# A change to a kernel

A Trainium2 kernel in Tile. Each change is traced through the code before it is run; then its result is given, and at the end why.

## The inputs

From the reference program:

~~~python
D_MODEL = 1024
BATCH = 1
SEQ = 256
DEPTH = 2
GRID_W = 64
CTX_LEN = 256
ATT_HEADS = 8
ATT_HEAD_DIM = 64
ATT_QK_DIM = ATT_HEADS * 2 * ATT_HEAD_DIM
ATT_V_DIM = ATT_HEADS * 2 * ATT_HEAD_DIM
Q_BLOCK = 128
ROPE_BASE = 10000.0
ROPE_PAIRS = ATT_HEAD_DIM // 4
SSD_D_INNER = 2 * D_MODEL
SSD_HEAD_DIM = 64
SSD_HEADS = SSD_D_INNER // SSD_HEAD_DIM
SSD_GROUPS = 8
SSD_STATE = 128
SSD_CONV = 5
SSD_CHUNK = 128
SSD_CONV_DIM = SSD_D_INNER + 2 * SSD_GROUPS * SSD_STATE
D_FF = 4 * D_MODEL
N_BRANCH = 2
N_MOD = 6
IN_DIM = 2 * ATT_QK_DIM + ATT_V_DIM + SSD_D_INNER + SSD_CONV_DIM + 2 * SSD_HEADS + N_BRANCH * D_MODEL
kernel_name = 'hybrid_diffattn_ssd_dit_trunk'
~~~

The reference program's inputs, by name, type and shape:

~~~text
x: float32 [1, 256, 1024]
c: float32 [1, 1024]
ctx: float32 [1, 256, 1024]
c_ctx: float32 [1024]
ada_w: float32 [2, 1024, 6144]
ada_b: float32 [2, 6144]
norm_mix_g: float32 [2, 1024]
w_in: float32 [2, 1024, 11328]
conv_w: float32 [2, 5, 4096]
conv_b: float32 [2, 4096]
dt_bias_f: float32 [2, 32]
dt_bias_b: float32 [2, 32]
a_log_f: float32 [2, 32]
a_log_b: float32 [2, 32]
ssd_d: float32 [2, 32]
ssd_norm_g: float32 [2, 2048]
lambda_q1: float32 [2, 64]
lambda_k1: float32 [2, 64]
lambda_q2: float32 [2, 64]
lambda_k2: float32 [2, 64]
attn_subln_g: float32 [2, 128]
w_attn_o: float32 [2, 1024, 1024]
w_ssd_o: float32 [2, 2048, 1024]
w_out: float32 [2, 1024, 1024]
norm_mlp_g: float32 [2, 1024]
w_mlp1: float32 [2, 1024, 4096]
w_mlp2: float32 [2, 4096, 1024]
final_norm_g: float32 [1024]
~~~

## The kernel

This version passes the check below. Parts that the changes do not touch are left out, as marked.

~~~python
import math
from contextlib import ExitStack
import numpy as np
import concourse.bass as bass
import concourse.tile as tile
from concourse import mybir
from concourse._compat import with_exitstack
F32 = mybir.dt.float32
F32R = mybir.dt.float32r
BF16 = mybir.dt.bfloat16
I32 = mybir.dt.int32
AF = mybir.ActivationFunctionType
ALU = mybir.AluOpType
AX = mybir.AxisListType
PSUM = bass.MemoryType.PSUM
DRAM = bass.MemoryType.DRAM
P = 128
D = 1024
KD = D // P
SEQ = 256
TOK = 512
NT = 4
DEPTH = 2
G = 8
HPG = 4
HD = 64
KF = 4
NV = 8 + 8 + 16 + 160 + 32 + 16 + 1 + 48
VB = 272
@with_exitstack
def trunk(ctx, tc, x_in, c_in, ada_w, wt, wb, pv, rows, consts, fin_g, out):
    nc = tc.nc
    V, A, PE, GP = nc.vector, nc.scalar, nc.tensor, nc.gpsimd
    pool = lambda name, bufs=1, **kw: ctx.enter_context(tc.tile_pool(name=name, bufs=bufs, **kw))
# ... lines 35 to 39 left out
    pp = pool("pp", bufs=3, space=PSUM)
    pm = pool("pm", bufs=5, space=PSUM)
    onecol = cp.tile([P, 1], F32, name="onecol")
    V.memset(onecol, 1.0)
    cact_d = dp.tile([P, 2, D], F32, name="cact_d")
    modcs = []
    for l in range(DEPTH):
        modcs.append(cp.tile([P, 48, 2], F32, name=f"modc{l}"))
    def S_tile(i, n=TOK):
        return sp.tile([P, n], F32, tag=f"S{i}", name=f"S{i}")
    def raw_tile(src, n):
        raw = wp.tile([P, n], F32, tag="raw", name="raw", bufs=4)
        nc.sync.dma_start(raw, src)
        return raw
    def load_w(src, n=D, eng=None):
        raw = raw_tile(src, n)
        hi = wp.tile([P, n], F32R, tag="whi", name="whi", bufs=3)
        A.copy(hi, raw)
        lo = wp.tile([P, n], F32R, tag="wlo", name="wlo", bufs=2)
        (eng or GP).tensor_sub(lo, raw, hi.bitcast(F32))
        return hi, lo
    def mm3(ps, w, xs, cols, first=True, last=True):
        hi, lo = w
        c = slice(*cols)
        nk = len(xs)
        for k, (xh, xl) in enumerate(xs):
            ks = slice(k * P, (k + 1) * P)
            PE.matmul(ps[:, c], lhsT=hi[:, ks], rhs=xh[:, c], start=first and k == 0, stop=False)
            PE.matmul(ps[:, c], lhsT=hi[:, ks], rhs=xl[:, c], start=False, stop=False)
            PE.matmul(ps[:, c], lhsT=lo[:, ks], rhs=xh[:, c], start=False, stop=last and k == nk - 1)
    def rsqrt_small(pl, y, x, shp):
        t = pl.tile(shp, F32, tag="nwt", name="nwt", bufs=2)
        V.tensor_scalar(t.bitcast(I32), x.bitcast(I32), 1, None, op0=ALU.logical_shift_right)
        V.tensor_scalar(y.bitcast(I32), t.bitcast(I32), -1.0, float(0x5F3759DF), op0=ALU.mult, op1=ALU.add)
        V.tensor_scalar(x, x, -0.5, None, op0=ALU.mult)
        for _ in range(3):
            V.tensor_mul(t, y, y)
            V.tensor_mul(t, t, x)
            V.scalar_tensor_tensor(out=y, in0=t, scalar=1.5, in1=y, op0=ALU.add, op1=ALU.mult)
    def rstd_bc(pl, parts, T, scale, eps, table=False):
        nt = T // P
        pss = []
        for t in range(nt):
            pss.append(pm.tile([P, 1], F32, tag="m", name="ps_ss"))
        for i, a in enumerate(parts):
            for t in range(nt):
                PE.matmul(pss[t], lhsT=a[:, t * P:(t + 1) * P], rhs=onecol, start=i == 0, stop=i == len(parts) - 1)
        m = pl.tile([P, nt], F32, tag="nm", name="nm", bufs=2)
        y = pl.tile([P, nt], F32, tag="ny", name="ny", bufs=2)
        for t in range(nt):
            V.tensor_scalar(m[:, t:t + 1], pss[t], scale, eps, op0=ALU.mult, op1=ALU.add)
        if table:
            A.activation(m, m, AF.Sqrt)
            V.reciprocal(y, m)
        else:
            rsqrt_small(pl, y, m, [P, nt])
        pb = pm.tile([P, T], F32, tag="m", name="ps_bc")
        for t in range(nt):
            PE.matmul(pb[:, t * P:(t + 1) * P], lhsT=y[:, t:t + 1].to_broadcast([P, P]), rhs=ident,
                      start=True, stop=True)
        return pb
    def sumsq(pl, accs, src, T, f):
        if f == 0:
            A.activation(accs, src, AF.Square)
            return [accs]
        sq = pl.tile([P, T], F32, tag="sq", name="sq", bufs=2)
        A.activation(sq, src, AF.Square)
        if f == KD - 1:
            return [accs, sq]
        V.tensor_add(accs, accs, sq)
        return [accs]
    def ada(pl, ca, l, tiles, streams, split=(), load=None):
        for f in tiles:
            raw = (load or raw_tile)(ada_w[l, f], D)
            for s in streams:
                junk = pl.tile([P, D], BF16, tag="junk", name="junk", bufs=2)
                if f in split:
                    pr = pl.tile([P, D], F32, tag="prod", name="prod", bufs=2)
                    GP.tensor_mul(pr, raw, ca[:, s, :])
                    A.activation(junk, pr, AF.Copy, scale=0.5, accum_out=modcs[l][:, f, s:s + 1])
                else:
                    V.tensor_tensor_reduce(out=junk, in0=raw, in1=ca[:, s, :], scale=0.5, scalar=0.0,
                                           op0=ALU.mult, op1=ALU.add, accum_out=modcs[l][:, f, s:s + 1])
    def ada_bias(l, f0, f1, ns):
        V.tensor_tensor(modcs[l][:, f0:f1, 0:ns], modcs[l][:, f0:f1, 0:ns],
                        pvs[l][:, 241 + f0:241 + f1].unsqueeze(2).to_broadcast([P, f1 - f0, ns]), op=ALU.add)
    def h_tiles():
        hs = []
        for k in range(KD):
            hi = hp.tile([P, TOK], F32R, tag=f"hh{k}", name=f"hh{k}")
            lo = hp.tile([P, TOK], F32R, tag=f"hl{k}", name=f"hl{k}")
            hs.append((hi, lo))
        return hs
    def make_h(pl, hs, xs, rb, aff, bof, s):
        a, b = s * SEQ, s * SEQ + SEQ
        for k in range(KD):
            t = pl.tile([P, SEQ], F32, tag="ht", name="ht", bufs=4)
            V.tensor_mul(t, xs[k][:, a:b], rb)
            V.tensor_scalar(t, t, aff[:, k, s:s + 1], bof[:, k, s:s + 1], op0=ALU.mult, op1=ALU.add)
            hi, lo = hs[k]
            A.copy(hi[:, a:b], t)
            GP.tensor_sub(lo[:, a:b], t, hi[:, a:b].bitcast(F32))
    npool = ctx.enter_context(tc.tile_pool(name="np", bufs=1))
    cst = cp.tile([P, 8 * P + 544], F32, name="cst")
    ident, Um, Lm, SLm, SUm, ones = (cst[:, i * P:(i + 1) * P] for i in range(6))
    Uc, Lc = cst[:, 6 * P + 544:7 * P + 544], cst[:, 7 * P + 544:8 * P + 544]
    cos = cst[:, 6 * P:6 * P + 256]
    sin = cst[:, 6 * P + 256:6 * P + 512]
    ind = cst[:, 6 * P + 512:6 * P + 544]
    pvs = []
    for l in range(DEPTH):
        pvs.append(cp.tile([P, NV], F32, name=f"pv{l}"))
    fing = cp.tile([P, KD], F32, name="fing")
    def load_consts():
        nc.sync.dma_start(cst, consts)
        for l in range(DEPTH):
            nc.sync.dma_start(pvs[l], pv[l])
        nc.sync.dma_start(fing, fin_g)
    parts = []
    with tc.tile_pool(name="t0", bufs=1) as t0:
        cact = t0.tile([P, 2, D], F32, name="cact")
        nc.sync.dma_start(cact, c_in)
        for s in range(2):
            ct = t0.tile([P, D], F32, tag="ct", name="ct", bufs=2)
            A.activation(ct, cact[:, s, :], AF.Tanh, scale=0.5)
            V.scalar_tensor_tensor(out=cact[:, s, :], in0=ct, scalar=1.0, in1=cact[:, s, :], op0=ALU.add, op1=ALU.mult)
        def early_raw(src, n):
            raw = t0.tile([P, n], F32, tag="eraw", name="eraw", bufs=11)
            nc.sync.dma_start(raw, src)
            return raw
        xs = []
        for f in range(16):
            ada(t0, cact, 0, (f,), (0, 1), split=(0, 2, 5, 7, 10, 12), load=early_raw)
            if 3 <= f < 11:
                k = f - 3
                t = S_tile(k)
                nc.sync.dma_start(t, x_in[:, k, :])
                xs.append(t)
                sq = t0.tile([P, TOK], F32, tag="sq", name="sq", bufs=8)
                A.activation(sq, t, AF.Square)
                parts.append(sq)
            if f == 12:
                load_consts()
                rb = rstd_bc(t0, parts, TOK, 1.0 / D, 1e-6)
                rbs2 = [rb[:, 0:SEQ], rb[:, SEQ:TOK]]
        nc.sync.dma_start(cact_d, cact)
    x_spill = [x_in[:, k, :] for k in range(KD)]
    for l in range(DEPTH):
        full = l < DEPTH - 1
        T = TOK if full else SEQ
        ntq = T // P
        chunks = (2, 3, 0, 1) if full else (0, 1)
        lam_init = 0.8 - 0.6 * math.exp(-0.3 * l)
        widx = [0]
        cnt = [0]
        def alt(n=2):
            cnt[0] += 1
            return V if not full and cnt[0] % n == 0 else GP
        def next_w(eng=None):
            i = widx[0]
            widx[0] += 1
            return load_w(wt[l, i], eng=eng)
        lay = ExitStack()
        lp = lay.enter_context(tc.tile_pool(name=f"lp{l}", bufs=1))
        pvl = pvs[l]
        nmg, nlg, sng = pvl[:, 0:8], pvl[:, 8:16], pvl[:, 16:32]
        cw, cb, dch, subg = pvl[:, 32:192], pvl[:, 192:224], pvl[:, 224:240], pvl[:, 240:241]
        modc = modcs[l]
        if l == 0:
            ada_bias(l, 0, 16, 2)
        aff1 = lp.tile([P, KD, 2], F32, name="aff1")
        V.scalar_tensor_tensor(out=aff1, in0=modc[:, 8:16, :], scalar=1.0,
                               in1=nmg.unsqueeze(2).to_broadcast([P, KD, 2]), op0=ALU.add, op1=ALU.mult)
        with tc.tile_pool(name=f"t1{l}", bufs=1) as t1:
            hs = h_tiles()
            for s in range(2):
                make_h(t1, hs, xs, rbs2[s], aff1, modc[:, 0:8, :], s)
        if l > 0:
            x_spill = []
            for k in range(KD):
                d = dp.tile([P, T], F32, tag=f"xd{k}", name=f"xd{k}")
                nc.sync.dma_start(d, xs[k][:, :T])
                x_spill.append(d)
        ph = ExitStack()
        wk = ph.enter_context(tc.tile_pool(name=f"wk{l}", bufs=1))
        def tmp(tag="th", bufs=2, n=TOK):
            return wk.tile([P, n], F32, tag=tag, name=tag, bufs=bufs)
        rowt = tmp("es", 4)[:, 0:384]
        nc.sync.dma_start(rowt, rows[l])
        lamp = tmp("es", 4)[:, 0:128].rearrange("p (a c) -> p a c", a=2)
        rl = rowt[:, 128:384].rearrange("p (a b c) -> p a b c", a=2, b=2)
        V.tensor_mul(lamp, rl[:, :, 0, :], rl[:, :, 1, :])
        lams = wk.tile([P, 2], F32, name="lams")
        V.tensor_reduce(lams, lamp, axis=AX.X, op=ALU.add)
        A.activation(lams, lams, AF.Exp)
        neglam = wk.tile([P, 1], F32, name="neglam")
        V.scalar_tensor_tensor(out=neglam, in0=lams[:, 1:2], scalar=-lam_init, in1=lams[:, 0:1],
                               op0=ALU.add, op1=ALU.subtract)
        subs = wk.tile([P, 1], F32, name="subs")
        V.tensor_scalar(subs, subg, 1.0 - lam_init, None, op0=ALU.mult)
        u = tmp("yz", 2)[:, :NT * 64].rearrange("p (t h) -> p t h", t=NT)
        vt = [[None, None] for _ in range(NT)]
        KP = ((0, 3), (3, 6), (6, 8))
        order = [(j, (0, 1, 2, 3)) for j in range(4)]
        if l:
            order = [(0, (0, 1)), (1, (0, 1)), (0, (2, 3)), (1, (2, 3))] + order[2:]
        for j, toks_ in order:
            psv = {}
            for t in toks_:
                if t % 2 == 0:
                    ps = pp.tile([P, TOK], F32, tag="pp", name="ps_v")
                else:
                    ps = pm.tile([P, TOK], F32, tag="m", name="ps_v2")
                psv[t] = ps
            for a, b in KP:
                o = j * KD * VB + a * VB
                hi, lo = load_w(wb[l, :, o:o + (b - a) * VB], n=(b - a) * VB, eng=alt())
                for t in toks_:
                    for k in range(a, b):
                        xh, xl = hs[k]
                        r = slice((k - a) * VB, (k - a + 1) * VB)
                        ts_ = slice(t * P, (t + 1) * P)
                        ps = psv[t]
                        PE.matmul(ps[:, :VB], lhsT=xh[:, ts_], rhs=hi[:, r], start=k == 0, stop=False)
                        PE.matmul(ps[:, :VB], lhsT=xl[:, ts_], rhs=hi[:, r], start=False, stop=False)
                        PE.matmul(ps[:, :VB], lhsT=xh[:, ts_], rhs=lo[:, r], start=False, stop=k == KD - 1)
            for t in toks_:
                ps = psv[t]
                if j == 0:
# ... lines 269 to 271 left out
                for half in range(2):
                    if vt[t][half] is None:
                        vt[t][half] = S_tile(2 * t + half)
                    a, b = max(lo_c, half * 512), min(hi_c, half * 512 + 512)
                    if a < b:
                        A.copy(vt[t][half][:, a - half * 512:b - half * 512], ps[:, a - c0:b - c0])
        def t256(tag, bufs):
            return tmp(tag, bufs)[:, :NT * 64].rearrange("p (t h) -> p t h", t=NT)
        dt = t256("aT", 2)
        e = t256("th", 2)
        s2 = t256("yz", 2)
        V.scalar_tensor_tensor(out=e, in0=u, scalar=-1.0, in1=u, op0=ALU.mult, op1=ALU.max)
        A.activation(e, e, AF.Exp, scale=-1.0)
        V.tensor_scalar(s2, e, 2.0, None, op0=ALU.add)
        V.reciprocal(s2, s2)
        V.tensor_mul(e, e, s2)
        V.tensor_mul(s2, e, e)
        V.tensor_scalar(dt, s2, 1.0 / 17.0, 1.0 / 15.0, op0=ALU.mult, op1=ALU.add)
        for q in (13, 11, 9, 7, 5, 3, 1):
            V.tensor_mul(dt, dt, s2)
            V.tensor_scalar(dt, dt, 1.0 / q, None, op0=ALU.add)
        V.tensor_scalar(u, u, 0.0, None, op0=ALU.max)
        V.tensor_scalar(e, e, 2.0, None, op0=ALU.mult)
        V.tensor_mul(dt, dt, e)
        V.tensor_add(dt, dt, u)
        ea = wk.tile([P, 64], F32, name="ea")
        A.activation(ea, rowt[:, 64:128], AF.Exp)
        V.tensor_scalar(ea, ea, -1.0, None, op0=ALU.mult)
        dta = t256("aT", 2)
        V.tensor_mul(dta, dt, ea.unsqueeze(1).to_broadcast([P, NT, 64]))
        ecs = wk.tile([P, NT, 64], F32, name="ecs")
        wst = wk.tile([P, NT, 64], F32, name="wst")
        cdec = wk.tile([P, NT, 64], F32, name="cdec")
        for dst, mf, mb in ((ecs, Um, Lm), (wst, SLm, SUm), (cdec, ones, ones)):
            ps = pm.tile([P, NT, 64], F32, tag="m", name="ps_cs")
# ... lines 307 to 310 left out
        for d in range(2):
            ps = pm.tile([P, NT, P], F32, tag="m", name="ps_ct")
# ... lines 313 to 317 left out
            csr = wk.tile([P, NT, P], F32R, name=f"csr{d}")
# ... lines 319 to 321 left out
            lt = wk.tile([P, NT, P], F32R, name=f"lt{d}")
# ... lines 323 to 331 left out
        V.tensor_scalar(ecs, ecs, 0.5, None, op0=ALU.mult)
        dt4 = wk.tile([P, NT, 64], F32, name="dt4")
        V.tensor_scalar(dt4, dt, 0.25, None, op0=ALU.mult)
        dch5 = wk.tile([P, 16], F32, name="dch5")
        V.tensor_scalar(dch5, dch, 0.5, None, op0=ALU.mult)
        sng5 = lp.tile([P, 16], F32, name="sng5")
        V.tensor_scalar(sng5, sng, 0.5, None, op0=ALU.mult)
        ssacc = npool.tile([P, TOK], F32, tag="acc", name="ssacc")[:, :T]
        yz_d, att_d = [], []
        def proj(n, eng=None, name="ps_p"):
            w = next_w(eng)
            ps = pp.tile([P, TOK], F32, tag="pp", name=name)
            mm3(ps, w, hs, (0, n))
            return ps
        def conv_silu(ps, wi, n, tag, bufs):
            ns = n // SEQ
            a = wk.tile([P, TOK], F32, tag=tag, name=tag, bufs=bufs)
# ... lines 349 to 361 left out
        def mixer(g, x2, b2, c2, qts):
            half, hc = g // 4, (g % 4) * P
            s0a = wk.tile([P, 4], F32, tag="s0a", name="s0a", bufs=2)
            ssa = wk.tile([P, 4], F32, tag="ssa", name="ssa", bufs=2)
            osb = wk.tile([P, 4, P], F32, tag="osb", name="osb", bufs=1)
# ... lines 367 to 369 left out
            def span(t):
                return (0, TOK) if t < 2 else (SEQ, SEQ)
            def scores(t):
                koff, nk = span(t)
                es = []
                mx = wk.tile([P, 4], F32, tag="mx", name="mx", bufs=4)
                for c in range(2):
                    ps = pm.tile([P, TOK], F32, tag="m", name="ps_sc")
# ... lines 378 to 394 left out
            def atr(t):
                koff, nk = span(t)
                pt = pm.tile([P, TOK], F32, tag="m", name="ps_at")
                for kt in range(nk // P):
                    PE.transpose(pt[:, kt * P:(kt + 1) * P], ets[t][:, kt * P:(kt + 1) * P], ident)
                aT = tmp("aT", 2)
                A.copy(aT[:, :nk], pt[:, :nk])
                ats[t] = aT
            def pvm(t):
                koff, nk = span(t)
                po = pm.tile([P, P], F32, tag="m", name="ps_o")
                for kt in range(nk // P):
                    PE.matmul(po, lhsT=ats[t][:, kt * P:(kt + 1) * P], rhs=vt[kt + koff // P][half][:, hc:hc + P],
                              start=kt == 0, stop=kt == nk // P - 1)
                A.activation(osb[:, t, :], po, AF.Square, accum_out=ssa[:, t:t + 1])
                A.copy(osb[:, t, :], po)
            def onorm():
                n = slice(0, ntq)
                y = wk.tile([P, 4], F32, tag="ya", name="ya", bufs=2)
                V.scalar_tensor_tensor(out=s0a[:, n], in0=s0a[:, n], scalar=1e-6, in1=s0a[:, n], op0=ALU.mult, op1=ALU.mult)
                V.scalar_tensor_tensor(out=s0a[:, n], in0=ssa[:, n], scalar=1.0 / P, in1=s0a[:, n], op0=ALU.mult, op1=ALU.add)
                rsqrt_small(wk, y[:, n], s0a[:, n], [P, ntq])
                for t in tq:
                    A.activation(osb[:, t, :], osb[:, t, :], AF.Copy, scale=y[:, t:t + 1])
            def oT():
                pt = pm.tile([P, TOK], F32, tag="m", name="ps_oT")
                for t in tq:
                    PE.transpose(pt[:, t * P:(t + 1) * P], osb[:, t, :], ident)
                if g % 2 == 0:
                    att_d.append(dp.tile([P, 2, T], F32, tag=f"att{g // 2}", name=f"att{g // 2}"))
                ao = tmp("yz", 2)
                A.activation(ao[:, :T], pt[:, :T], AF.Copy, scale=subs)
                nc.sync.dma_start(att_d[g // 2][:, g % 2, :], ao[:, :T])
            xtok = wk.tile([P, NT, 2 * P], F32, tag="xtok", name="xtok")
            btok = wk.tile([P, NT, P], F32, tag="btok", name="btok")
            hf = slice(4 * g, 4 * g + 4)
            hb = slice(32 + 4 * g, 36 + 4 * g)
            Hs, xds, cbs, Es, Ms, Rs = {}, {}, {}, {}, {}, {}
            ysb = wk.tile([P, ntq, HPG, HD], F32, tag="ysb", name="ysb")
            y1 = wk.tile([P, 2, T], F32, tag="y1", name="y1")
            def toks():
                for i in range(2):
                    pt = pm.tile([P, NT, P], F32, tag="m", name="ps_xt")
                    for t in range(NT):
                        PE.transpose(pt[:, t, :], x2[i][:, t * P:(t + 1) * P], ident)
                    A.mul(xtok[:, :, i * P:(i + 1) * P], pt, 0.5)
                pt = pm.tile([P, NT, P], F32, tag="m", name="ps_bt")
                for t in range(NT):
                    PE.transpose(pt[:, t, :], b2[:, t * P:(t + 1) * P], ident)
                A.mul(btok, pt, 0.5)
            def xdec(t, d):
                xd = wk.tile([P, HPG, HD], F32, tag="xd", name="xd", bufs=2)
                V.tensor_tensor(xd, xtok[:, t, :].rearrange("p (h e) -> p h e", h=HPG),
                                wst[:, t, hf if d == 0 else hb].unsqueeze(2).to_broadcast([P, HPG, HD]), op=ALU.mult)
                xds[t, d] = xd
            def state(t, d, nxt):
                ps = pm.tile([P, HPG, HD], F32, tag="m", name="ps_st")
                PE.matmul(ps, lhsT=btok[:, t, :], rhs=xds[t, d], start=True, stop=True)
                hh = hf if d == 0 else hb
                if nxt not in Hs:
                    Hs[nxt] = wk.tile([P, 2, HPG, HD] if nxt < 2 else [P, HPG, HD], F32, tag=f"H{nxt}", name=f"H{nxt}")
                H = Hv(nxt, d)
                if t == (2, 3)[d]:
                    A.copy(H, ps)
                else:
                    V.tensor_tensor(H, Hv(t, d), cdec[:, t, hh].unsqueeze(2).to_broadcast([P, HPG, HD]), op=ALU.mult)
                    V.tensor_add(H, H, ps)
            def Hv(t, d):
                return Hs[t][:, d] if t < 2 else Hs[t]
            def rbuild(t):
                for d in range(2):
                    R = wk.tile([P, HPG, P], F32R, tag="R", name="R", bufs=4)
                    for h in range(HPG):
                        GP.tensor_scalar(R[:, h, :], csrs[d][:, t, :].bitcast(F32), ind[:, 4 * g + h:4 * g + h + 1], 1.0,
                                         op0=ALU.mult, op1=ALU.mult)
                    Rs.setdefault(t, []).append(R)
            def cbm(t):
                tk = slice(t * P, (t + 1) * P)
                pcb = pm.tile([P, P], F32, tag="m", name="ps_cb")
                PE.matmul(pcb, lhsT=b2[:, tk], rhs=c2[:, tk], start=True, stop=True)
                cbu = wk.tile([P, P], F32, tag="cbu", name="cbu", bufs=2)
                V.tensor_mul(cbu, pcb, Um)
                cbl = wk.tile([P, P], F32, tag="cbl", name="cbl", bufs=2)
                V.tensor_mul(cbl, pcb, Lm)
                M = wk.tile([P, HPG, P], F32, tag="M", name="M", bufs=2)
# ... lines 480 to 484 left out
            def seg(t):
                E = wk.tile([P, HPG, P], F32, tag="E", name="E", bufs=1)
                pss = []
                for d in range(2):
                    pse = pm.tile([P, HPG, P], F32, tag="m", name="ps_sg")
                    PE.matmul(pse, lhsT=lts[d][:, t, :], rhs=Rs[t][d], start=True, stop=True)
                    pss.append(pse)
                A.copy(E, pss[0])
                V.tensor_tensor(E, E, pss[1], op=ALU.min)
                A.activation(E, E, AF.Exp)
                V.tensor_mul(Ms[t], Ms[t], E)
            def ych(t):
                tk = slice(t * P, (t + 1) * P)
                M = Ms[t]
                py = pm.tile([P, 2, P], F32, tag="m", name="ps_y")
                for h in range(HPG):
                    o = (h % 2) * HD
                    PE.matmul(py[o:o + HD, h // 2, :], lhsT=xtok[:, t, h * HD:(h + 1) * HD], rhs=M[:, h, :],
                              start=True, stop=True)
                dirs = [d for d in range(2) if not ((t == 2 and d == 0) or (t == 3 and d == 1))]
                pz = pm.tile([P, 2, HPG, HD], F32, tag="m", name="ps_z")
                d0, d1 = dirs[0], dirs[-1] + 1
                PE.matmul(pz[:, d0:d1], lhsT=c2[:, tk], rhs=Hs[t] if t >= 2 else Hs[t][:, d0:d1], start=True, stop=True)
                for i in range(2):
                    V.scalar_tensor_tensor(out=y1[:, i, tk], in0=x2[i][:, tk], scalar=dch5[:, 2 * g + i:2 * g + i + 1],
                                           in1=py[:, i, :], op0=ALU.mult, op1=ALU.add)
                for h in range(HPG):
                    for d in dirs:
                        w = ecs[:, t, d * 32 + 4 * g + h:d * 32 + 4 * g + h + 1]
                        if d == dirs[0]:
                            A.activation(ysb[:, t, h, :], pz[:, d, h, :], AF.Copy, scale=w)
                        else:
                            V.scalar_tensor_tensor(out=ysb[:, t, h, :], in0=pz[:, d, h, :], scalar=w,
                                                   in1=ysb[:, t, h, :], op0=ALU.mult, op1=ALU.add)
            def yout():
                yd = dp.tile([P, 2, T], F32, tag=f"yz{g}", name=f"yz{g}")
                for i in range(2):
                    pt = pm.tile([P, TOK], F32, tag="m", name="ps_yT")
                    for t in tq:
                        PE.transpose(pt[:, t * P:(t + 1) * P], ysb[:, t, 2 * i:2 * i + 2, :], ident)
                    yz = tmp("yz", 2)
                    V.tensor_add(yz[:, :T], y1[:, i, :], pt[:, :T])
                    V.tensor_mul(yz[:, :T], yz[:, :T], z2s[g][i][:, :T])
                    nc.sync.dma_start(yd[:, i, :], yz[:, :T])
                    if g == 0 and i == 0:
                        A.activation(ssacc, yz[:, :T], AF.Square)
                    else:
                        sq = tmp()
                        A.activation(sq[:, :T], yz[:, :T], AF.Square)
                        V.tensor_add(ssacc, ssacc, sq[:, :T])
                yz_d.append(yd)
            if full:
                toks(); xdec(2, 0); xdec(3, 1); rbuild(2); yield
                cbm(2); state(2, 0, 3); state(3, 1, 2); scores(0); xdec(3, 0); xdec(2, 1); yield
# ... lines 539 to 546 left out
                yout()
            else:
                toks(); xdec(2, 0); xdec(3, 1); rbuild(0); yield
                scores(0); state(2, 0, 3); state(3, 1, 2); xdec(3, 0); xdec(2, 1); yield
# ... lines 551 to 559 left out
        def step():
            for gen in list(live):
                if next(gen, 0) == 0:
                    live.remove(gen)
        def rope(raw, qk):
# ... lines 565 to 570 left out
            q0 = wk.tile([P, 2, TOK], F32R, tag="q0", name="q0")
            q1 = wk.tile([P, 2, TOK], F32R, tag="q1", name="q1")
            kl = wk.tile([P, TOK], F32R, tag="kl", name="kl")
# ... lines 574 to 581 left out
        z2s = {}
        def zproj(g):
            z2s[g] = []
            for i in range(2):
                step()
                ps = proj(T)
                t = tmp()
                A.activation(t[:, :T], ps[:, :T], AF.Tanh, scale=0.5)
                z = wk.tile([P, T], F32, tag=f"z2{i}", name=f"z2{i}")
                V.scalar_tensor_tensor(out=z, in0=t[:, :T], scalar=1.0, in1=ps[:, :T], op0=ALU.add, op1=ALU.mult)
                z2s[g].append(z)
        for g in range(G):
# ... lines 594 to 602 left out
            qk = wk.tile([P, 2, TOK], F32, tag="qk", name="qk", bufs=1)
# ... lines 604 to 626 left out
        hpool = late.enter_context(tc.tile_pool(name=f"hpool{l}", bufs=1))
        todo = []
        if full:
            lt_pool = late.enter_context(tc.tile_pool(name="late", bufs=1))
            cact = lt_pool.tile([P, 2, D], F32, name="cact2")
# ... lines 632 to 634 left out
        def more_ada(n=1):
            for _ in range(min(n, len(todo))):
                al, f, st = todo.pop(0)
                ada(lt_pool, cact, al, (f,), st)
        gp = ExitStack()
        gpool = gp.enter_context(tc.tile_pool(name=f"gp{l}", bufs=2))
        yp = gp.enter_context(tc.tile_pool(name=f"yp{l}", bufs=1))
        def pair_split(r, dst, scale):
            for i in range(2):
                rv = r[:, i * T:(i + 1) * T]
                if scale is not None:
                    V.tensor_scalar(rv, rv, scale[:, i:i + 1], None, op0=ALU.mult)
                hi, lo = dst(i)
                A.copy(hi, rv)
                (V if i == 0 else GP).tensor_sub(lo, rv, hi.bitcast(F32))
                yield hi, lo
        def big(tag, k):
            hi = yp.tile([P, T], F32R, tag=f"{tag}h{k}", name=f"{tag}h{k}")
            lo = yp.tile([P, T], F32R, tag=f"{tag}l{k}", name=f"{tag}l{k}")
            return hi, lo
        tgs, att, yzs = [], [], []
        for f in range(KD):
            ps = proj(T, alt())
            t = yp.tile([P, T], F32, name=f"gs{f}")
            A.activation(t, ps[:, :T], AF.Tanh, scale=0.5)
            tgs.append(t)
            more_ada()
        for j in range(4):
            r = raw_tile(att_d[j].rearrange("p a t -> p (a t)"), 2 * T)
            att += pair_split(r, lambda i: big('A', 2 * j + i), None)
        def yz_load(j):
            r = raw_tile(yz_d[j].rearrange("p a t -> p (a t)"), 2 * T)
            return pair_split(r, lambda i: big("B" if j < 4 else "A", (2 * j + i) % 8), sng5[:, 2 * j:2 * j + 2])
        for f in range(KD):
            w = next_w(alt())
            pa = pp.tile([P, TOK], F32, tag="pp", name="ps_ao")
            mm3(pa, w, att, (0, T))
            V.scalar_tensor_tensor(out=m1[f], in0=m1[f], scalar=1.0, in1=pa[:, :T], op0=ALU.add, op1=ALU.mult)
            if f % 2:
                yzs += yz_load(f // 2)
            more_ada()
        rbs = rstd_bc(lp, [ssacc], T, 0.25 / 2048.0, 1e-6)
        for f in range(KD):
            V.scalar_tensor_tensor(out=tgs[f], in0=tgs[f], scalar=1.0, in1=rbs, op0=ALU.add, op1=ALU.mult)
        mg = []
        for q in range(2):
            for f in range(KD):
                pa = pp.tile([P, TOK], F32, tag="pp", name="ps_so")
                mm3(pa, next_w(alt()), yzs[8 * q:8 * q + 8], (0, T))
                t = gpool.tile([P, T], F32, tag="gt", name="gt")
                V.tensor_mul(t, tgs[f], pa[:, :T])
                more_ada()
                if q == 0:
                    GP.tensor_add(m1[f], m1[f], t)
                    if f < 4:
                        yzs += yz_load(4 + f)
                else:
                    V.tensor_add(t, t, m1[f])
                    hi, lo = big("B", f)
                    A.copy(hi, t)
                    V.tensor_sub(lo, t, hi.bitcast(F32))
                    mg.append((hi, lo))
        if full:
            ada_bias(0, 16, 48, 2)
        segs = [(0, 0, SEQ)] + ([(1, SEQ, TOK)] if full else [])
        ns = len(segs)
        mod2h = lp.tile([P, KD, ns], F32, name="mod2h")
        V.tensor_scalar(mod2h, modc[:, 16:24, 0:ns], 0.5, None, op0=ALU.mult)
        aff2 = lp.tile([P, KD, ns], F32, name="aff2")
        V.scalar_tensor_tensor(out=aff2, in0=modc[:, 32:40, 0:ns], scalar=1.0,
                               in1=nlg.unsqueeze(2).to_broadcast([P, KD, ns]), op0=ALU.add, op1=ALU.mult)
        warm = lp.tile([P, 1], F32, name="warm")
        ml = ExitStack()
        xs = []
        for f in range(KD):
            xt = S_tile(f, T)
            nc.sync.dma_start(xt, x_spill[f])
            xs.append(xt)
        hs = h_tiles()
        w0 = widx[0]
        def resid(pl, s, gate, xs_in, tag, ss, f0=0):
            a, b = s * SEQ, s * SEQ + SEQ
            acc = pl.tile([P, SEQ], F32, tag=f"ac{s}", name=f"ac{s}")
            parts = None
            for f in range(KD):
                w = next_w(alt() if not full else (V if f % 2 else GP))
                ps = pp.tile([P, TOK], F32, tag="pp", name=tag)
                mm3(ps, w, xs_in, (a, b))
                V.scalar_tensor_tensor(out=xs[f][:, a:b], in0=ps[:, a:b], scalar=gate[:, f, s:s + 1], in1=xs[f][:, a:b],
                                       op0=ALU.mult, op1=ALU.add)
                parts = sumsq(pl, acc, xs[f][:, a:b], SEQ, f)
                if ss and f == 2:
                    A.activation(warm, acc[:, 0:1], AF.Sqrt)
            return rstd_bc(hpool, parts, SEQ, 1.0 / D, 1e-6, table=True)
        for s in range(ns):
            widx[0] = w0
            rb = resid(hpool, s, mod2h, mg, "ps_out", s == 0)
            make_h(hpool, hs, xs, rb, aff2, modc[:, 24:32, :], s)
        gp.close()
        mp = ml.enter_context(tc.tile_pool(name=f"mp{l}", bufs=1))
        for q in range(KF):
            rs = []
            pss = {}
            nsplit = 3 if q == 0 and full else 0
            w0 = widx[0]
            for j in range(nsplit):
                pss[j] = pp.tile([P, TOK], F32, tag="pp", name="ps_h")
                mm3(pss[j], next_w(V if j % 2 else GP), hs, (0, SEQ))
            widx[0] = w0
            for j in range(8):
                if j < nsplit:
                    ps = pss[j]
                    mm3(ps, next_w(V if j % 2 else GP), hs, (SEQ, TOK))
                else:
                    ps = proj(T, alt(3))
                r = mp.tile([P, T], F32, tag="r", name="r", bufs=3)
                V.tensor_scalar(r, ps[:, :T], 0.0, None, op0=ALU.max)
                V.tensor_mul(r, r, ps[:, :T])
                hi = mp.tile([P, TOK], F32R, tag=f"rh{j}", name=f"rh{j}", bufs=2)
                lo = mp.tile([P, TOK], F32R, tag=f"rl{j}", name=f"rl{j}", bufs=2)
                A.copy(hi[:, :T], r)
                V.tensor_sub(lo[:, :T], r, hi[:, :T].bitcast(F32))
                rs.append((hi, lo))
                if j < 6:
                    more_ada()
            if q < KF - 1:
                for f in range(KD):
                    w = next_w(alt(3))
                    ps = pp.tile([P, TOK], F32, tag="pp", name="ps_m2")
                    mm3(ps, w, rs, (0, T))
                    for s, a, b in segs:
                        V.scalar_tensor_tensor(out=xs[f][:, a:b], in0=ps[:, a:b], scalar=modc[:, 40 + f, s:s + 1],
                                               in1=xs[f][:, a:b], op0=ALU.mult, op1=ALU.add)
                    more_ada()
            else:
                if full:
                    ada_bias(1, 0, 16, 2)
                    ada_bias(1, 16, 48, 1)
                w0 = widx[0]
                rbs2 = []
                for s in range(ns):
                    widx[0] = w0
                    rbs2.append(resid(hpool, s, modc[:, 40:48, :], rs, "ps_m2", False))
        ml.close()
        late.close()
        if not full:
            for f in range(KD):
                V.tensor_mul(xs[f], xs[f], rbs2[0])
                A.activation(xs[f], xs[f], AF.Copy, scale=fing[:, f:f + 1])
                nc.sync.dma_start(out[:, f, :], xs[f])
        lay.close()
def _tiles(w):
    kt, n = w.shape[0] // P, w.shape[1] // P
    return w.reshape(kt, P, n, P).transpose(2, 1, 0, 3)
def _layout(inp):
    f = lambda a: np.ascontiguousarray(np.asarray(a))
    inp = {k: np.asarray(v) for k, v in inp.items()}
    cols = lambda a: a.reshape(-1, P).T
    arr = {}
    xc = np.concatenate([inp["x"][0], inp["ctx"][0]], 0)
    arr["x_in"] = f(xc.T.reshape(KD, P, TOK).transpose(1, 0, 2))
    arr["c_in"] = f(np.broadcast_to(np.stack([inp["c"][0], inp["c_ctx"]]), (P, 2, D)))
    arr["ada_w"] = f(inp["ada_w"].transpose(0, 2, 1).reshape(DEPTH, 48, P, D))
    wts, wbs, pvs, rws = [], [], [], []
    for l in range(DEPTH):
        wi = inp["w_in"][l]
        sec = lambda o, n: _tiles(wi[:, o:o + n])
        q, k, z = sec(0, 1024), sec(1024, 1024), sec(3072, 2048)
        x, b, c = sec(5120, 2048), sec(7168, 1024), sec(8192, 1024)
        ga, gs = sec(9280, 1024), sec(10304, 1024)
        ao = _tiles(inp["w_attn_o"][l])
        so = _tiles(inp["w_ssd_o"][l]).reshape(8, P, 2, 8, P).transpose(0, 2, 1, 3, 4)
        wo = _tiles(inp["w_out"][l])
        m1 = _tiles(inp["w_mlp1"][l])
        m2 = _tiles(inp["w_mlp2"][l]).reshape(8, P, KF, 8, P).transpose(2, 0, 1, 3, 4)
        t = []
        for g in range(G):
            t += [x[2 * g], x[2 * g + 1], b[g], c[g], q[g], k[g]]
            t += [z[2 * g - 2], z[2 * g - 1]] if g else []
        t += [z[14], z[15]]
        t += list(ga) + list(gs) + list(ao)
        t += list(so[:, 0]) + list(so[:, 1])
        t += list(wo)
        for i in range(KF):
            t += list(m1[8 * i:8 * i + 8]) + list(m2[i])
        wts.append(np.stack(t).reshape(len(t), P, D))
        dv = np.concatenate([wi[:, 9216:9280], wi[:, 2048:3072]], 1)
        wbs.append(dv.reshape(KD, P, 4, VB).transpose(1, 2, 0, 3).reshape(P, 4 * KD * VB))
# ... lines 823 to 827 left out
        rw = np.concatenate([inp["dt_bias_f"][l], inp["dt_bias_b"][l], inp["a_log_f"][l], inp["a_log_b"][l],
                             inp["lambda_q1"][l], inp["lambda_k1"][l], inp["lambda_q2"][l], inp["lambda_k2"][l]])
# ... lines 830 to 838 left out
    arr["consts"] = f(np.concatenate([m.astype(np.float32) for m in masks]
                                     + [np.tile(cs, (4, 1)), np.concatenate([-sn, sn, -sn, sn], 0), np.tile(np.eye(32), (4, 1))]
# ... lines 841 to 843 left out
_ORDER = ["x_in", "c_in", "ada_w", "wt", "wb", "pv", "rows", "consts", "fin_g"]
def kernel(**inputs):
    import concourse.bacc as bacc
    from concourse.bass_utils import run_bass_kernel_spmd
    arr = _layout(inputs)
    nc = bacc.Bacc("TRN2", target_bir_lowering=False, num_devices=1)
    args = [nc.dram_tensor(n, arr[n].shape, mybir.dt.from_np(arr[n].dtype), kind="ExternalInput").ap() for n in _ORDER]
    out = nc.dram_tensor("out", (P, KD, SEQ), F32, kind="ExternalOutput").ap()
    with tile.TileContext(nc) as tc:
        trunk(tc, *args, out)
    r = run_bass_kernel_spmd(nc, [arr], core_ids=[0])
    o = r.results[0]["out"]
    return np.ascontiguousarray(o.transpose(1, 0, 2).reshape(D, SEQ).T)[None]
~~~

## The check

Each version is built for the chip and then run in the instruction-level simulator with its race detector on. The run must end, and the outputs must be finite and agree with the reference within bounds. A version can fail by a data race, a semaphore race, a deadlock, NaN or inf, wrong values, a read of memory that it has not written, or a refusal by the build. The simulator fills memory that was never written with NaN and refuses most reads of bytes that still belong to an earlier tile. Tile gives a tile its slot at its first write; tiles of one tag take their slots in the order in which the code first writes them, while other ready work may be reordered; a deadlock over slots is found when the kernel is built.

## Change 1, to the kernel above

~~~diff
--- before.py
+++ after.py
@@ -130,15 +130,19 @@
             lo = hp.tile([P, TOK], F32R, tag=f"hl{k}", name=f"hl{k}")
             hs.append((hi, lo))
         return hs
-    def make_h(pl, hs, xs, rb, aff, bof, s):
+    def make_h(pl, hs, xs, rb, aff, bof, s, k):
         a, b = s * SEQ, s * SEQ + SEQ
-        for k in range(KD):
-            t = pl.tile([P, SEQ], F32, tag="ht", name="ht", bufs=4)
-            V.tensor_mul(t, xs[k][:, a:b], rb)
-            V.tensor_scalar(t, t, aff[:, k, s:s + 1], bof[:, k, s:s + 1], op0=ALU.mult, op1=ALU.add)
-            hi, lo = hs[k]
-            A.copy(hi[:, a:b], t)
-            GP.tensor_sub(lo[:, a:b], t, hi[:, a:b].bitcast(F32))
+        t = pl.tile([P, SEQ], F32, tag="ht", name="ht", bufs=3)
+        V.tensor_mul(t, xs[k][:, a:b], rb)
+        V.tensor_scalar(t, t, aff[:, k, s:s + 1], bof[:, k, s:s + 1], op0=ALU.mult, op1=ALU.add)
+        hi, lo = hs[k]
+        A.copy(hi[:, a:b], t)
+        GP.tensor_sub(lo[:, a:b], t, hi[:, a:b].bitcast(F32))
+    def affine(l, f0, g0, ns):
+        a = npool.tile([P, KD, 2], F32, tag=f"aff{f0}{l}", name=f"aff{f0}{l}")
+        V.scalar_tensor_tensor(out=a[:, :, 0:ns], in0=modcs[l][:, f0:f0 + 8, 0:ns], scalar=1.0,
+                               in1=pvs[l][:, g0:g0 + 8].unsqueeze(2).to_broadcast([P, KD, ns]), op0=ALU.add, op1=ALU.mult)
+        return a
     npool = ctx.enter_context(tc.tile_pool(name="np", bufs=1))
     cst = cp.tile([P, 8 * P + 544], F32, name="cst")
     ident, Um, Lm, SLm, SUm, ones = (cst[:, i * P:(i + 1) * P] for i in range(6))
@@ -158,11 +162,18 @@
     parts = []
     with tc.tile_pool(name="t0", bufs=1) as t0:
         cact = t0.tile([P, 2, D], F32, name="cact")
-        nc.sync.dma_start(cact, c_in)
+        orow = t0.tile([1, P], F32, name="orow")
+        V.memset(orow, 1.0)
         for s in range(2):
-            ct = t0.tile([P, D], F32, tag="ct", name="ct", bufs=2)
-            A.activation(ct, cact[:, s, :], AF.Tanh, scale=0.5)
-            V.scalar_tensor_tensor(out=cact[:, s, :], in0=ct, scalar=1.0, in1=cact[:, s, :], op0=ALU.add, op1=ALU.mult)
+            cr = t0.tile([1, D], F32, name=f"cr{s}")
+            nc.sync.dma_start(cr, c_in[s:s + 1, :])
+            for h in range(2):
+                hs_ = slice(h * 512, h * 512 + 512)
+                pc = pp.tile([P, 512], F32, tag="pp", name="ps_c")
+                PE.matmul(pc, lhsT=orow, rhs=cr[:, hs_], start=True, stop=True)
+                ct = t0.tile([P, 512], F32, tag="ct", name="ct", bufs=2)
+                A.activation(ct, pc, AF.Tanh, scale=0.5)
+                V.scalar_tensor_tensor(out=cact[:, s, hs_], in0=ct, scalar=1.0, in1=pc, op0=ALU.add, op1=ALU.mult)
         def early_raw(src, n):
             raw = t0.tile([P, n], F32, tag="eraw", name="eraw", bufs=11)
             nc.sync.dma_start(raw, src)
@@ -179,10 +190,13 @@
                 A.activation(sq, t, AF.Square)
                 parts.append(sq)
             if f == 12:
-                load_consts()
                 rb = rstd_bc(t0, parts, TOK, 1.0 / D, 1e-6)
                 rbs2 = [rb[:, 0:SEQ], rb[:, SEQ:TOK]]
+        load_consts()
         nc.sync.dma_start(cact_d, cact)
+        ada_bias(0, 0, 16, 2)
+        aff1 = affine(0, 8, 0, 2)
+    t1 = ctx.enter_context(tc.tile_pool(name="t1", bufs=1))
     x_spill = [x_in[:, k, :] for k in range(KD)]
     for l in range(DEPTH):
         full = l < DEPTH - 1
@@ -206,15 +220,14 @@
         cw, cb, dch, subg = pvl[:, 32:192], pvl[:, 192:224], pvl[:, 224:240], pvl[:, 240:241]
         modc = modcs[l]
         if l == 0:
-            ada_bias(l, 0, 16, 2)
-        aff1 = lp.tile([P, KD, 2], F32, name="aff1")
-        V.scalar_tensor_tensor(out=aff1, in0=modc[:, 8:16, :], scalar=1.0,
-                               in1=nmg.unsqueeze(2).to_broadcast([P, KD, 2]), op0=ALU.add, op1=ALU.mult)
-        with tc.tile_pool(name=f"t1{l}", bufs=1) as t1:
             hs = h_tiles()
-            for s in range(2):
-                make_h(t1, hs, xs, rbs2[s], aff1, modc[:, 0:8, :], s)
-        if l > 0:
+        def h_ctx():
+            for k in range(KD):
+                make_h(t1, hs, xs, rbs2[1], aff1, modc[:, 0:8, :], 1, k)
+        if l == 0:
+            for k in range(KD):
+                make_h(t1, hs, xs, rbs2[0], aff1, modc[:, 0:8, :], 0, k)
+        else:
             x_spill = []
             for k in range(KD):
                 d = dp.tile([P, T], F32, tag=f"xd{k}", name=f"xd{k}")
@@ -237,13 +250,14 @@
                                op0=ALU.add, op1=ALU.subtract)
         subs = wk.tile([P, 1], F32, name="subs")
         V.tensor_scalar(subs, subg, 1.0 - lam_init, None, op0=ALU.mult)
-        u = tmp("yz", 2)[:, :NT * 64].rearrange("p (t h) -> p t h", t=NT)
+        u = tmp("rw", 1)[:, :NT * 64].rearrange("p (t h) -> p t h", t=NT)
         vt = [[None, None] for _ in range(NT)]
         KP = ((0, 3), (3, 6), (6, 8))
         order = [(j, (0, 1, 2, 3)) for j in range(4)]
-        if l:
-            order = [(0, (0, 1)), (1, (0, 1)), (0, (2, 3)), (1, (2, 3))] + order[2:]
-        for j, toks_ in order:
+        order = [(0, (0, 1)), (1, (0, 1)), (0, (2, 3)), (1, (2, 3))] + order[2:]
+        for i, (j, toks_) in enumerate(order):
+            if i == 1:
+                h_ctx()
             psv = {}
             for t in toks_:
                 if t % 2 == 0:
@@ -279,7 +293,7 @@
             return tmp(tag, bufs)[:, :NT * 64].rearrange("p (t h) -> p t h", t=NT)
         dt = t256("aT", 2)
         e = t256("th", 2)
-        s2 = t256("yz", 2)
+        s2 = t256("yz", 1)
         V.scalar_tensor_tensor(out=e, in0=u, scalar=-1.0, in1=u, op0=ALU.mult, op1=ALU.max)
         A.activation(e, e, AF.Exp, scale=-1.0)
         V.tensor_scalar(s2, e, 2.0, None, op0=ALU.add)
@@ -422,7 +436,7 @@
                     PE.transpose(pt[:, t * P:(t + 1) * P], osb[:, t, :], ident)
                 if g % 2 == 0:
                     att_d.append(dp.tile([P, 2, T], F32, tag=f"att{g // 2}", name=f"att{g // 2}"))
-                ao = tmp("yz", 2)
+                ao = tmp("yz", 1)
                 A.activation(ao[:, :T], pt[:, :T], AF.Copy, scale=subs)
                 nc.sync.dma_start(att_d[g // 2][:, g % 2, :], ao[:, :T])
             xtok = wk.tile([P, NT, 2 * P], F32, tag="xtok", name="xtok")
@@ -522,15 +536,15 @@
                     pt = pm.tile([P, TOK], F32, tag="m", name="ps_yT")
                     for t in tq:
                         PE.transpose(pt[:, t * P:(t + 1) * P], ysb[:, t, 2 * i:2 * i + 2, :], ident)
-                    yz = tmp("yz", 2)
-                    V.tensor_add(yz[:, :T], y1[:, i, :], pt[:, :T])
-                    V.tensor_mul(yz[:, :T], yz[:, :T], z2s[g][i][:, :T])
-                    nc.sync.dma_start(yd[:, i, :], yz[:, :T])
+                    yz = y1[:, i, :]
+                    V.tensor_add(yz, yz, pt[:, :T])
+                    V.tensor_mul(yz, yz, z2s[g][i])
+                    nc.sync.dma_start(yd[:, i, :], yz)
                     if g == 0 and i == 0:
-                        A.activation(ssacc, yz[:, :T], AF.Square)
+                        A.activation(ssacc, yz, AF.Square)
                     else:
                         sq = tmp()
-                        A.activation(sq[:, :T], yz[:, :T], AF.Square)
+                        A.activation(sq[:, :T], yz, AF.Square)
                         V.tensor_add(ssacc, ssacc, sq[:, :T])
                 yz_d.append(yd)
             if full:
@@ -673,7 +687,8 @@
             if f % 2:
                 yzs += yz_load(f // 2)
             more_ada()
-        rbs = rstd_bc(lp, [ssacc], T, 0.25 / 2048.0, 1e-6)
+            if f == 4:
+                rbs = rstd_bc(lp, [ssacc], T, 0.25 / 2048.0, 1e-6)
         for f in range(KD):
             V.scalar_tensor_tensor(out=tgs[f], in0=tgs[f], scalar=1.0, in1=rbs, op0=ALU.add, op1=ALU.mult)
         mg = []
@@ -700,9 +715,7 @@
         ns = len(segs)
         mod2h = lp.tile([P, KD, ns], F32, name="mod2h")
         V.tensor_scalar(mod2h, modc[:, 16:24, 0:ns], 0.5, None, op0=ALU.mult)
-        aff2 = lp.tile([P, KD, ns], F32, name="aff2")
-        V.scalar_tensor_tensor(out=aff2, in0=modc[:, 32:40, 0:ns], scalar=1.0,
-                               in1=nlg.unsqueeze(2).to_broadcast([P, KD, ns]), op0=ALU.add, op1=ALU.mult)
+        aff2 = affine(l, 32, 8, ns)
         warm = lp.tile([P, 1], F32, name="warm")
         ml = ExitStack()
         xs = []
@@ -712,7 +725,7 @@
             xs.append(xt)
         hs = h_tiles()
         w0 = widx[0]
-        def resid(pl, s, gate, xs_in, tag, ss, f0=0):
+        def resid(pl, s, gate, xs_in, tag, ss, after=None):
             a, b = s * SEQ, s * SEQ + SEQ
             acc = pl.tile([P, SEQ], F32, tag=f"ac{s}", name=f"ac{s}")
             parts = None
@@ -725,11 +738,17 @@
                 parts = sumsq(pl, acc, xs[f][:, a:b], SEQ, f)
                 if ss and f == 2:
                     A.activation(warm, acc[:, 0:1], AF.Sqrt)
+                if after:
+                    after(f)
             return rstd_bc(hpool, parts, SEQ, 1.0 / D, 1e-6, table=True)
+        rb2 = []
         for s in range(ns):
             widx[0] = w0
-            rb = resid(hpool, s, mod2h, mg, "ps_out", s == 0)
-            make_h(hpool, hs, xs, rb, aff2, modc[:, 24:32, :], s)
+            rb2.append(resid(hpool, s, mod2h, mg, "ps_out", s == 0,
+                             (lambda k: make_h(t1, hs, xs, rb2[0], aff2, modc[:, 24:32, :], 0, k)) if s else None))
+        if not full:
+            for k in range(KD):
+                make_h(t1, hs, xs, rb2[0], aff2, modc[:, 24:32, :], 0, k)
         gp.close()
         mp = ml.enter_context(tc.tile_pool(name=f"mp{l}", bufs=1))
         for q in range(KF):
@@ -740,6 +759,8 @@
             for j in range(nsplit):
                 pss[j] = pp.tile([P, TOK], F32, tag="pp", name="ps_h")
                 mm3(pss[j], next_w(V if j % 2 else GP), hs, (0, SEQ))
+                for k in ((), (0, 1, 2, 3), (4, 5, 6, 7))[j]:
+                    make_h(t1, hs, xs, rb2[1], aff2, modc[:, 24:32, :], 1, k)
             widx[0] = w0
             for j in range(8):
                 if j < nsplit:
@@ -770,11 +791,14 @@
                 if full:
                     ada_bias(1, 0, 16, 2)
                     ada_bias(1, 16, 48, 1)
+                    aff1 = affine(1, 8, 0, 2)
+                    hs = h_tiles()
                 w0 = widx[0]
                 rbs2 = []
                 for s in range(ns):
                     widx[0] = w0
-                    rbs2.append(resid(hpool, s, modc[:, 40:48, :], rs, "ps_m2", False))
+                    rbs2.append(resid(hpool, s, modc[:, 40:48, :], rs, "ps_m2", False,
+                                      (lambda k: make_h(t1, hs, xs, rbs2[0], aff1, modcs[1][:, 0:8, :], 0, k)) if s else None))
         ml.close()
         late.close()
         if not full:
@@ -793,7 +817,7 @@
     arr = {}
     xc = np.concatenate([inp["x"][0], inp["ctx"][0]], 0)
     arr["x_in"] = f(xc.T.reshape(KD, P, TOK).transpose(1, 0, 2))
-    arr["c_in"] = f(np.broadcast_to(np.stack([inp["c"][0], inp["c_ctx"]]), (P, 2, D)))
+    arr["c_in"] = f(np.stack([inp["c"][0], inp["c_ctx"]]))
     arr["ada_w"] = f(inp["ada_w"].transpose(0, 2, 1).reshape(DEPTH, 48, P, D))
     wts, wbs, pvs, rws = [], [], [], []
     for l in range(DEPTH):
~~~

### Trace

1. The diff, in order.
- `make_h` handles one `k` per call; `ht` goes from 4 to 3 buffers.
- `affine` makes `aff80`, `aff320`, `aff81` and `aff321` in `npool`.
- `c_in` becomes [2, 1024]; rows `cr{s}` are broadcast by a K=1 matmul with `orow` into `pp` banks, and `cact` is written in 512-column halves.
- `load_consts()` moves from before `rstd_bc` at `f == 12` to after the 16-trip loop; `ada_bias` and `aff1` follow it.
- Pool `t1` becomes permanent. Stream 0 of `hs` is built before the V projection, and stream 1 at `i == 1` through `h_ctx`.
- `u` moves to tag `rw`, and `yz` drops to one buffer. `yout` works in place in `y1`.
- `rbs` is computed at `f == 4`; `aff2` comes from `affine`.
- `resid` gains `after`; the remaining `make_h` calls move into `resid`, the first MLP block and the end of layer 0.

2. The `c_in` path. `PE.matmul(pc, lhsT=orow, rhs=cr[:, hs_])` has stationary [1,128] and moving [1,512], giving [128,512] fp32: one 2 KiB bank. `orow` is memset and `cr` is loaded by DMA first. For s=0,h=0 columns 0:512 of `cact[:,0]` are written; for s=1,h=1 columns 512:1024 of `cact[:,1]`, so all four pieces are covered before `ada` reads them. The `scalar_tensor_tensor` has `ct` in SBUF and `pc` in PSUM. The Trainium skill's PSUM page allows a VectorE instruction at most one PSUM tensor input, so this is legal. The host array [2,1024] matches `c_in[s:s+1, :]`.

3. The moved constants: who writes `cst` before its first read? The tile is made by `cst = cp.tile(...)`, and `ident` is its columns 0:128. The only printed writer is `nc.sync.dma_start(cst, consts)` inside `load_consts`, whose only call now stands after `for f in range(16)`.
- Trips f=0..2: `ada` alone, using `raw`, `cact`, `modcs[0]`; no constant.
- Trips f=3..10: the same, with `x_in` loads and squares into `parts` (8 tiles); no constant.
- Trip f=12: `rb = rstd_bc(t0, parts, TOK, 1.0 / D, 1e-6)`, with T=512 and nt=4. Its first matmuls read `onecol`, which is memset. `rsqrt_small` reads `m`, written just before.
- Still at f=12: `PE.matmul(pb[:, t * P:(t + 1) * P], lhsT=y[:, t:t + 1].to_broadcast([P, P]), rhs=ident, ...)` for t=0..3. Each reads all 128 columns of `ident`.

At that point in the code no instruction has written any byte of `cst`. In the version before, `load_consts()` was the line directly above this call.

4. Could the later DMA still be ordered ahead of the read? Tile derives its dependencies from the access history in code order. The matmul comes first and the DMA second, so the relation is write-after-read: the load must follow the four matmuls. Reordering of ready work cannot turn that into read-after-write. Could an omitted line write `cst`? The omitted lines before trip 12 are 35 to 39, which precede the creation of `cst`, so they cannot. The read is therefore of a tile without a write, and under the slot rule without a slot either. If the build lets it through, the bytes are unwritten fill or another tile's data. `pb` feeds `rbs2`, then both streams of `hs`, so the bad values would reach everything.

5. `ada_bias(0, 0, 16, 2)` and `affine(0, 8, 0, 2)` read `pvs[0]`. They stand after `load_consts()`, and `modcs[0]` columns 0:16 are complete after f=15. Those reads are covered; the fault of step 3 is confined to `ident`.

6. `h_ctx` against the V tiles. At i=0, tokens (0,1) are projected and `vt[t][half] = S_tile(2 * t + half)` wants slots S0 and S2, still held by `xs[0]` and `xs[2]`, which `h_ctx` reads later. If `sp` has one buffer, does this close a cycle? The copy into `vt[0][0]` waits for the release of `xs[0]`; that needs `V.tensor_mul(t, xs[0][:, 256:512], rb)`. This multiply needs an `ht` slot and `rbs2[1]`, and its followers write `hs` columns 256:512, while the i=0 matmuls read columns 0:256. None depends on the `vt` copy, so they are ready work that can go ahead. No cycle in the printed lines.

7. `hs` across layers. `hs = h_tiles()` at q=3 follows the last `proj` of layer 0; the remaining `mm3` matmuls read `rs`. In `resid` with s=1, `after(f)` runs for k=0..7 with `rbs2[0]` and `aff1 = affine(1, 8, 0, 2)`, both already made. Layer 1 keeps that `hs` since only `l == 0` makes new tiles, and `h_ctx` fills columns 256:512 before tokens 2 and 3 at i=2. Each half is written before it is read.

8. The first MLP block. With `full`, j=0 builds nothing, j=1 builds k=0..3, j=2 builds k=4..7 from `rb2[1]`. The j=0..2 matmuls use `(0, SEQ)`, stream 0, written during `resid` s=1. The later `(SEQ, TOK)` matmuls follow all eight calls. In layer 1 `nsplit` is 0 and the `not full` loop fills stream 0. Indices close.

9. `yout` in place: `V.tensor_add(yz, yz, pt[:, :T])` has exact-overlap SBUF input and output plus one PSUM input; `z2s[g][i]` is [P,T], matching `y1[:, i, :]`. The store and Square follow the multiply. `rbs` at f=4 reads `ssacc` once the mixers are done, if the omitted lines drain them as before. `u` in `rw` and `s2` in `yz` no longer share a slot, so one `yz` buffer suffices for the dt chain. The SBUF total cannot be formed, with pool and conv lines left out; permanent `ht` is 3 KiB against 2 KiB saved by `yz`, plus whatever `rw` costs.

10. Weighing. The broadcast, the `S` slots, the moved `make_h` calls and the in-place `yout` close on their lines. The read of `ident` in `rstd_bc` at f=12 ahead of its only load does not, and it holds on every schedule because the load is recorded after the read. The forecast is a read of never-written memory; a builder refusal, a deadlock found in the build, or NaN from the fill are less likely names for the same fault.

Verdict before the run: it reads memory that it has not written, or goes out of bounds (chance of passing: 3 in 100).

### Result

The version read memory that it had not written, or went out of bounds.

~~~text
RuntimeError: Attempt to read data for sbuf tensor cst_83 (id: 9) accessed memory that's uninitialized
~~~

## Trying a fix

Step 3 found it: the tensor `cst_83` of the message is `cst`, read as `ident` by `rstd_bc` at `f == 12`. A repair must write columns 0:128 before that call; loading only those there keeps the remaining constants after the loop.

~~~diff
--- before.py
+++ after.py
@@ -156,5 +156,5 @@
     fing = cp.tile([P, KD], F32, name="fing")
     def load_consts():
-        nc.sync.dma_start(cst, consts)
+        nc.sync.dma_start(cst[:, P:8 * P + 544], consts[:, P:8 * P + 544])
         for l in range(DEPTH):
             nc.sync.dma_start(pvs[l], pv[l])
@@ -191,4 +191,5 @@
                 parts.append(sq)
             if f == 12:
+                nc.sync.dma_start(cst[:, 0:P], consts[:, 0:P])
                 rb = rstd_bc(t0, parts, TOK, 1.0 / D, 1e-6)
                 rbs2 = [rb[:, 0:SEQ], rb[:, SEQ:TOK]]
~~~

The four matmuls into `pb` now follow a recorded write of all 128 columns of `ident`, and `load_consts` fills the disjoint columns 128:1568 before the masks and rotary tables are used. No tile or buffer is added, and the earlier version had already got through the build. The remaining risk is a second fault that the first one hid, in `h_ctx`, the carried `hs` or the left-out lines; it looks small. Chance of passing: 86 in 100.

The patched version passed the check.

The run confirms that loading columns 0:128 before `rstd_bc` and the rest after the loop cures the fault; the patched version was not run on a chip. It gives up only the late load of those 128 columns, and the rest of the change stands. Calling `rstd_bc` after `load_consts()` would be another place to mend, which was not tried. The two edits were tested only together.

## Why change 1 failed

The rule comes from the message, a read of uninitialized memory, and the order comes from the code: a reader traced before a load gets no wait on it. Before the change, `load_consts()` stood directly above the `rstd_bc` call and protected the read. A chip would be harmed as well: the matmul would multiply by whatever SBUF held. This was not run on a chip.

The trace in hindsight. The forecast was right. Step 3 decided it, by finding the sole printed writer of `cst` and the trip at which `ident` is first read; step 4 rightly rejected that reordering could rescue the read.

One phrase in step 9 is wrong: before the change `u` and `s2` shared the tag `yz`, which had two buffers, so they did not share a slot. Step 6 takes `sp` to have one buffer, the tightest case, because its line is left out, and relies on the scheduler running ready `make_h` work ahead of the waiting `vt` copy. Steps 6 to 9 concern later code, which the stopped run does not show beyond its build.

The result settles the doubt in step 4: the build let the read through and the simulator refused it. The patched version, which differs only in how the constants are loaded, passed; in the simulator that also bears out the conclusions of steps 2 and 6 to 9, and it shows that the SBUF total which step 9 could not form fits.

To carry over. When a change moves a tile's load or other first write later, list every slice view of that tile and find its first reader, helper functions included; a reader traced before the write gets no wait on it.
